# Retimed expert-query projections and routing windows for the first two token tiles

A Trainium2 kernel in raw Bass, reviewed for correctness before it was run.

## The reference

~~~python
import math
import jax, jax.numpy as jnp
from jax import lax
import numpy as np
D_MODEL = 1024
BATCH = 1
SEQ = 1024
DEPTH = 1
DEC_BATCH = 8
DEC_SEQ = 8
PAST_LEN = 8192
PAGE_SIZE = 128
D_LRU = D_MODEL // 2
LRU_HEADS = 8
LRU_HD = D_LRU // LRU_HEADS
LRU_CONV = 4
LRU_C = 8.0
D_SC = D_MODEL // 4
SC_CONV = 3
MEM_HEADS = 4
MEM_HD = (D_MODEL // 4) // MEM_HEADS
D_MEM = MEM_HEADS * MEM_HD
N_MEM = 256
D_MIX = D_LRU + D_SC + D_MEM
D_IN = 2 * D_LRU + 3 * D_SC + D_MEM
PEER_HEADS = 8
N_KEYS = 128
N_EXPERTS = N_KEYS * N_KEYS
PEER_DK = 256
PEER_TOPK = 16
PEER_BLOCK = 128
LN_EPS = 1e-5
RMS_EPS = 1e-6
DEEPNORM_ALPHA = (2.0 * DEPTH) ** 0.25
DEEPNORM_BETA = (8.0 * DEPTH) ** -0.25
kernel_name = 'hymba_rglru_shortconv_peer_step'
def _layernorm(x, g, b):
    xf = x.astype(jnp.float32)
    mu = jnp.mean(xf, axis=-1, keepdims=True)
    var = jnp.mean(jnp.square(xf - mu), axis=-1, keepdims=True)
    y = (xf - mu) * lax.rsqrt(var + LN_EPS) * g.astype(jnp.float32) + b.astype(jnp.float32)
    return y.astype(x.dtype)
def _rmsnorm(x, g):
    xf = x.astype(jnp.float32)
    y = xf * lax.rsqrt(jnp.mean(jnp.square(xf), axis=-1, keepdims=True) + RMS_EPS) * g.astype(jnp.float32)
    return y.astype(x.dtype)
def _causal_dwconv(x, buf, w):
    width = w.shape[0]
    s = x.shape[1]
    full = jnp.concatenate([buf.astype(x.dtype), x], axis=1)
    y = full[:, 0:s] * w[0]
    for k in range(1, width):
        y = y + full[:, k:k + s] * w[k]
    return y, full[:, full.shape[1] - (width - 1):]
def _linear_scan(a, b, h0):
    b = b.at[:, 0].add(a[:, 0] * h0)
    def comb(l, r):
        return (l[0] * r[0], r[0] * l[1] + r[1])
    _, h = lax.associative_scan(comb, (a, b), axis=1)
    return h
def _mem_kv(mem, w_mem_kv):
    bsz = mem.shape[0]
    kv = jnp.einsum('bmd,de->bme', mem, w_mem_kv)
    k, v = jnp.split(kv, 2, axis=-1)
    return (k.reshape(bsz, N_MEM, MEM_HEADS, MEM_HD), v.reshape(bsz, N_MEM, MEM_HEADS, MEM_HD))
def _mixer(x, mem_k, mem_v, lru_buf, h0, sc_buf, lp):
    bsz, s, _ = x.shape
    proj = jnp.einsum('bsd,de->bse', x, lp['w_in'])
    cuts = [D_LRU, 2 * D_LRU, 2 * D_LRU + D_SC, 2 * D_LRU + 2 * D_SC, 2 * D_LRU + 3 * D_SC]
    xl, gate, sc_b, sc_c, sc_x, q = jnp.split(proj, cuts, axis=-1)
    xc, new_lru_buf = _causal_dwconv(xl, lru_buf, lp['lru_conv_w'])
    xc = xc + lp['lru_conv_b']
    xh = xc.reshape(bsz, s, LRU_HEADS, LRU_HD)
    r = jax.nn.sigmoid(jnp.einsum('bshi,hij->bshj', xh, lp['w_rg_a']).reshape(bsz, s, D_LRU) + lp['b_rg_a'])
    i = jax.nn.sigmoid(jnp.einsum('bshi,hij->bshj', xh, lp['w_rg_x']).reshape(bsz, s, D_LRU) + lp['b_rg_x'])
    log_a = LRU_C * r.astype(jnp.float32) * jax.nn.log_sigmoid(lp['lru_lambda'].astype(jnp.float32))
    a = jnp.exp(log_a)
    bt = jnp.sqrt(-jnp.expm1(2.0 * log_a)) * (i * xc).astype(jnp.float32)
    h = _linear_scan(a, bt, h0.astype(jnp.float32))
    y_lru = h.astype(x.dtype) * jax.nn.gelu(gate, approximate=False)
    u, new_sc_buf = _causal_dwconv(sc_c * sc_x, sc_buf, lp['sc_conv_w'])
    y_sc = sc_b * u
    qh = q.reshape(bsz, s, MEM_HEADS, MEM_HD)
    sc = jnp.einsum('bshd,bmhd->bhsm', qh, mem_k).astype(jnp.float32) * (MEM_HD ** -0.5)
    p = jax.nn.softmax(sc, axis=-1).astype(x.dtype)
    y_mem = jnp.einsum('bhsm,bmhd->bshd', p, mem_v).reshape(bsz, s, D_MEM)
    y = jnp.concatenate([_rmsnorm(y_lru, lp['g_lru']), _rmsnorm(y_sc, lp['g_sc']), _rmsnorm(y_mem, lp['g_mem'])], axis=-1)
    out = jnp.einsum('bse,ed->bsd', y, lp['w_out'])
    return out, new_lru_buf, h[:, -1], new_sc_buf
def _peer(x, wq, keys, u_tab, v_tab):
    bsz, s, d = x.shape
    t = bsz * s
    n_blk = -(-t // PEER_BLOCK)
    xt = jnp.pad(x.reshape(t, d), ((0, n_blk * PEER_BLOCK - t), (0, 0))).reshape(n_blk, PEER_BLOCK, d)
    def block(xb):
        qb = jnp.einsum('td,de->te', xb, wq).reshape(PEER_BLOCK, PEER_HEADS, 2, PEER_DK // 2)
        sk = jnp.einsum('thpd,hpkd->thpk', qb, keys).astype(jnp.float32)
        v1, i1 = lax.top_k(sk[:, :, 0], PEER_TOPK)
        v2, i2 = lax.top_k(sk[:, :, 1], PEER_TOPK)
        cand = (v1[..., :, None] + v2[..., None, :]).reshape(PEER_BLOCK, PEER_HEADS, PEER_TOPK * PEER_TOPK)
        top_s, ci = lax.top_k(cand, PEER_TOPK)
        e = (jnp.take_along_axis(i1, ci // PEER_TOPK, axis=-1) * N_KEYS
             + jnp.take_along_axis(i2, ci % PEER_TOPK, axis=-1))
        g = jax.nn.softmax(top_s, axis=-1).astype(xb.dtype)
        act = jax.nn.gelu(jnp.einsum('td,thkd->thk', xb, u_tab[e]), approximate=False)
        return jnp.einsum('thk,thkd->td', g * act, v_tab[e])
    out = lax.map(block, xt).reshape(n_blk * PEER_BLOCK, d)[:t]
    return out.reshape(bsz, s, d)
def _layer(x, mem_k, mem_v, lru_buf, h0, sc_buf, lp):
    m, nb, nh, ns = _mixer(x, mem_k, mem_v, lru_buf, h0, sc_buf, lp)
    x = _layernorm(DEEPNORM_ALPHA * x + m, lp['ln1_g'], lp['ln1_b'])
    f = _peer(x, lp['peer_wq'], lp['peer_keys'], lp['peer_u'], lp['peer_v'])
    x = _layernorm(DEEPNORM_ALPHA * x + f, lp['ln2_g'], lp['ln2_b'])
    return x, nb, nh, ns
def setup_inputs(seed: int = 0) -> dict:
    key = jax.random.key(seed)
    ks = jax.random.split(key, 40)
    f32 = jnp.float32
    nrm = lambda k, shape, sc: jax.random.normal(k, shape, f32) * sc
    L = DEPTH
    u_lam = jax.random.uniform(ks[10], (L, D_LRU), f32, 0.9, 0.999)
    s_lam = u_lam ** (1.0 / LRU_C)
    lam = jnp.log(s_lam) - jnp.log1p(-s_lam)
    w_k = nrm(ks[13], (L, D_MODEL, D_MEM), D_MODEL ** -0.5)
    w_v = nrm(ks[14], (L, D_MODEL, D_MEM), DEEPNORM_BETA * D_MODEL ** -0.5)
    return {
        'x_prompt': nrm(ks[0], (BATCH, SEQ, D_MODEL), 1.0),
        'x_sample': nrm(ks[1], (DEC_BATCH, DEC_SEQ, D_MODEL), 1.0),
        'mem_prompt': nrm(ks[2], (BATCH, N_MEM, D_MODEL), 1.0),
        'cache_mem_k': nrm(ks[3], (L, DEC_BATCH, N_MEM, MEM_HEADS, MEM_HD), 1.0),
        'cache_mem_v': nrm(ks[4], (L, DEC_BATCH, N_MEM, MEM_HEADS, MEM_HD), DEEPNORM_BETA),
        'state_lru_conv': nrm(ks[5], (L, DEC_BATCH, LRU_CONV - 1, D_LRU), 1.0),
        'state_lru_h': nrm(ks[6], (L, DEC_BATCH, D_LRU), 0.5),
        'state_sc_conv': nrm(ks[7], (L, DEC_BATCH, SC_CONV - 1, D_SC), 1.0),
        'w_in': nrm(ks[8], (L, D_MODEL, D_IN), D_MODEL ** -0.5),
        'lru_conv_w': nrm(ks[9], (L, LRU_CONV, D_LRU), LRU_CONV ** -0.5),
        'lru_conv_b': nrm(ks[11], (L, D_LRU), 0.01),
        'w_rg_a': nrm(ks[12], (L, LRU_HEADS, LRU_HD, LRU_HD), LRU_HD ** -0.5),
        'b_rg_a': nrm(ks[15], (L, D_LRU), 0.01),
        'w_rg_x': nrm(ks[16], (L, LRU_HEADS, LRU_HD, LRU_HD), LRU_HD ** -0.5),
        'b_rg_x': nrm(ks[17], (L, D_LRU), 0.01),
        'lru_lambda': lam,
        'sc_conv_w': nrm(ks[18], (L, SC_CONV, D_SC), SC_CONV ** -0.5),
        'w_mem_kv': jnp.concatenate([w_k, w_v], axis=-1),
        'g_lru': 1.0 + nrm(ks[19], (L, D_LRU), 0.02),
        'g_sc': 1.0 + nrm(ks[20], (L, D_SC), 0.02),
        'g_mem': 1.0 + nrm(ks[21], (L, D_MEM), 0.02),
        'w_out': nrm(ks[22], (L, D_MIX, D_MODEL), DEEPNORM_BETA * D_MIX ** -0.5),
        'ln1_g': 1.0 + nrm(ks[23], (L, D_MODEL), 0.02),
        'ln1_b': nrm(ks[24], (L, D_MODEL), 0.02),
        'peer_wq': nrm(ks[25], (L, D_MODEL, PEER_HEADS * PEER_DK), D_MODEL ** -0.5),
        'peer_keys': nrm(ks[26], (L, PEER_HEADS, 2, N_KEYS, PEER_DK // 2), (PEER_DK // 2) ** -0.5),
        'peer_u': nrm(ks[27], (L, N_EXPERTS, D_MODEL), D_MODEL ** -0.5),
        'peer_v': nrm(ks[28], (L, N_EXPERTS, D_MODEL), DEEPNORM_BETA),
        'ln2_g': 1.0 + nrm(ks[29], (L, D_MODEL), 0.02),
        'ln2_b': nrm(ks[30], (L, D_MODEL), 0.02),
    }
def reference(x_prompt, x_sample, mem_prompt, cache_mem_k, cache_mem_v, state_lru_conv, state_lru_h,
              state_sc_conv, w_in, lru_conv_w, lru_conv_b, w_rg_a, b_rg_a, w_rg_x, b_rg_x, lru_lambda,
              sc_conv_w, w_mem_kv, g_lru, g_sc, g_mem, w_out, ln1_g, ln1_b, peer_wq, peer_keys, peer_u,
              peer_v, ln2_g, ln2_b):
    xp, xs = x_prompt, x_sample
    bsz = x_prompt.shape[0]
    mk_p, mv_p, lc_p, lh_p, sc_p, lc_s, lh_s, sc_s = [], [], [], [], [], [], [], []
    for l in range(DEPTH):
        lp = {'w_in': w_in[l], 'lru_conv_w': lru_conv_w[l], 'lru_conv_b': lru_conv_b[l],
              'w_rg_a': w_rg_a[l], 'b_rg_a': b_rg_a[l], 'w_rg_x': w_rg_x[l], 'b_rg_x': b_rg_x[l],
              'lru_lambda': lru_lambda[l], 'sc_conv_w': sc_conv_w[l], 'g_lru': g_lru[l], 'g_sc': g_sc[l],
              'g_mem': g_mem[l], 'w_out': w_out[l], 'ln1_g': ln1_g[l], 'ln1_b': ln1_b[l],
              'peer_wq': peer_wq[l], 'peer_keys': peer_keys[l], 'peer_u': peer_u[l], 'peer_v': peer_v[l],
              'ln2_g': ln2_g[l], 'ln2_b': ln2_b[l]}
        mk, mv = _mem_kv(mem_prompt, w_mem_kv[l])
        xp, nb, nh, ns = _layer(xp, mk, mv,
                                jnp.zeros((bsz, LRU_CONV - 1, D_LRU), xp.dtype),
                                jnp.zeros((bsz, D_LRU), jnp.float32),
                                jnp.zeros((bsz, SC_CONV - 1, D_SC), xp.dtype), lp)
        mk_p.append(mk); mv_p.append(mv); lc_p.append(nb); lh_p.append(nh); sc_p.append(ns)
        xs, nb, nh, ns = _layer(xs, cache_mem_k[l], cache_mem_v[l], state_lru_conv[l], state_lru_h[l],
                                state_sc_conv[l], lp)
        lc_s.append(nb); lh_s.append(nh); sc_s.append(ns)
    mem_k_prompt = jnp.stack(mk_p)
    mem_v_prompt = jnp.stack(mv_p)
    lru_conv_prompt = jnp.stack(lc_p)
    lru_h_prompt = jnp.stack(lh_p)
    sc_conv_prompt = jnp.stack(sc_p)
    lru_conv_sample = jnp.stack(lc_s)
    lru_h_sample = jnp.stack(lh_s)
    sc_conv_sample = jnp.stack(sc_s)
    return (xp, xs, mem_k_prompt, mem_v_prompt, lru_conv_prompt, lru_h_prompt, sc_conv_prompt,
            lru_conv_sample, lru_h_sample, sc_conv_sample)
_drawn_inputs = setup_inputs
def setup_inputs(seed=0):
    import zlib
    import numpy as np
    out = dict(_drawn_inputs(seed))
    spreads = {}
    factors = {'b_rg_a': 21.987,
     'b_rg_x': 6.535,
     'g_sc': 3.08,
     'g_mem': 3.0,
     'ln2_g': 8.544,
     'ln2_b': 8.103,
     'g_lru': 3.064}
    for name, (base, spread) in spreads.items():
        noise = np.random.default_rng([zlib.crc32(name.encode()), seed]).standard_normal(out[name].shape)
        drawn = base * np.exp(spread * noise) if base else spread * noise
        out[name] = __import__('jax').numpy.asarray(drawn.astype(out[name].dtype))
    for name, factor in factors.items():
        out[name] = (out[name] * factor).astype(out[name].dtype)
    return out
~~~

## The kernel before

This version passed the check below.

Parts that the change does not touch are left out, as marked.

~~~python
import numpy as np
import concourse.bass as bass
from concourse import mybir
F32 = mybir.dt.float32
U32 = mybir.dt.uint32
ALU = mybir.AluOpType
ACT = mybir.ActivationFunctionType
AX = mybir.AxisListType
P = 128
D = 1024
KD = D // P
SEQ, SB, SS = 1024, 8, 8
NS = SB * SS
NT = SEQ + NS
D_LRU, D_SC, D_MEM = 512, 256, 256
CL, CS, CM = D_LRU // P, D_SC // P, D_MEM // P
HD, MH, NM = 64, 4, 256
MC = NM // P
LRU_CONV, SC_CONV = 4, 3
PH, DK, NK, TOPK = 8, 128, 128, 16
SIDES = 2 * PH
TILES = SEQ // P
RING = 8
SETS = 4
COLS = 8
HALF = D // 2
WIN = 3
ALPHA = 2.0 ** 0.25
LN_EPS, RMS_EPS = 1e-5, 1e-6
LRU_C = 8.0
LOW = -3.0e38
PARAMS = [("conv_w", LRU_CONV * CL), ("conv_b", CL), ("b_a", CL), ("b_x", CL), ("lam", CL),
          ("sc_w", SC_CONV * CS), ("g", CL + CS + CM), ("h0", CL * SB)]
PCOL, NPAR = {}, 0
for _n, _w in PARAMS:
    PCOL[_n] = NPAR
    NPAR += _w
STATES = [("conv_p", CL * 3), ("h_p", CL), ("sc_p", CS * 2), ("conv_s", CL * SB * 3), ("h_s", CL * SB),
          ("sc_s", CS * SB * 2)]
SCOL, NST = {}, 0
for _n, _w in STATES:
    SCOL[_n] = NST
    NST += _w
GROUPS_OF = [(0, c, m, hs) for h0 in (0, 4) for ms, each in (((0, 1), 2), ((2, 3), 4))
             for hs in (list(range(h, h + each)) for h in range(h0, h0 + 4, each)) for m in ms for c in range(4)] + \
            [(t, c, m, list(range(PH if t < TILES else 4))) for t in range(1, TILES + 1) for m in range(4)
             for c in range(4)]
SLOT = [(t, c, m, h, g, i) for g, (t, c, m, hs) in enumerate(GROUPS_OF) for i, h in enumerate(hs)]
NSLOT = len(SLOT)
TILE_END = [max(n for n in range(NSLOT) if SLOT[n][0] == t) + 1 for t in range(TILES + 1)]
SIDE_END = [max(n for n in range(NSLOT) if SLOT[n][0] == t and SLOT[n][1] < 2) + 1 for t in range(TILES)]
UNIT = [(t, k) for t in range(TILES + 1) for k in range(4 if t < TILES else 2)]
NUNIT = len(UNIT)
def window(u):
    t, k = UNIT[u]
    if t == 0:
        return ((None, 0), (None, 0), (34, 15), (49, 15))[k]
    if t == 1:
        return 64 + 16 * k, 16
    if t == 3:
        return 320 + 16 * k, 16
    return 128 * (t - 1) + 32 * k, 32
AT = {window(u)[0]: u for u in range(1, NUNIT) if window(u)[0] is not None}
BLOCKS = [(0, 384, 384, 3), (384, 384, 384, 3), (768, 256, 320, 3)]
LEAD = -200
BASE = [LEAD, 80, 368]
LRU = [x for c in range(CL) for x in (("lx", c), ("lg", c))]
SC = [x for i in range(CS) for x in (("sx", i), ("sb", i), ("sC", i))]
PROJ0 = [("lx", 0), ("qp", 0), ("lx", 1), ("qp", 1), ("lg", 0), ("lx", 2), ("lg", 1), ("lx", 3),
         ("lg", 2), ("sx", 0), ("sb", 0), ("sC", 0), ("lg", 3), ("sb", 1), ("sx", 1), ("sC", 1)]
PROJ1 = [("qp", 0), ("qp", 1)] + [x for c in range(3) for x in (LRU[2 * c], LRU[2 * c + 1], SC[c])] + LRU[6:] + SC[3:]
PROJ = [PROJ0, PROJ1, PROJ1]
IS_PROJ = set(PROJ0)
W_COL = {("lx", c): c for c in range(CL)}
W_COL.update({("lg", c): CL + c for c in range(CL)})
W_COL.update({("sb", i): 2 * CL + i for i in range(CS)})
W_COL.update({("sC", i): 2 * CL + CS + i for i in range(CS)})
W_COL.update({("sx", i): 2 * CL + 2 * CS + i for i in range(CS)})
W_COL.update({("qp", i): 2 * CL + 3 * CS + i for i in range(CM)})
GROUPS = [(2, [6, 7], D_MEM), (0, [0, 1, 2, 3], D_LRU), (1, [4, 5], D_SC)]
ROUNDS = [6, 6, 4]
G_MEM, G_LRU, G_SC = 0, 1, 2
PLAN = {"pe": [], "act": [], "dve": [], "sp": []}
def stored(t):
    return t in (0, 2, 4, 5)
def stores(i, t):
    return 16 * sum(stored(v) for v in range(i, t + 1, 3))
def put(eng, step, b, name, arg=0):
    PLAN[eng].append((step, b, name, arg))
def plan_norm(b, ti, x):
    for half in range(2):
        put("dve", x + half / 2, b, "ls", (ti, half))
    put("dve", x + 1, b, "l1", ti)
    put("act", x + 3, b, "dv", ti)
    for half in range(2):
        put("dve", x + 4 + half / 2, b, "l2", (ti, half))
def plan_later_block(b):
    o = BASE[b]
    put("sp", o - 6, b, "xT")
    put("sp", o + 150, b, "ln")
    for i, (name, c) in enumerate(PROJ[b]):
        put("pe", o + 8 * i, b, "half", (name, c))
        put("pe", o + 8 * i + 4, b, name, c)
        put("act", o + 8 * i + (6 if i < 14 else 7), b, name, c)
    for c in range(CL):
        x = o + 16 + 24 * c
        put("dve", x + 9, b, "cv", c)
        put("pe", x + 15, b, "gr", c)
        put("act", x + 15, b, "sr", c)
        put("pe", x + 15, b, "gi", c)
        put("act", x + 15, b, "si", c)
        put("act", x + 16, b, "ta", c)
        put("dve", x + 18, b, "ra", c)
        put("dve", x + 20, b, "rc", c)
        put("act", x + 23, b, "sd", c)
        put("dve", x + 25, b, "re", c)
    put("dve", o + 89, b, "sh", 0)
    put("dve", o + 128, b, "sh", 1)
    def attend(r, x):
        put("dve", x + 1, b, "mx", r)
        put("act", x + 2, b, "ex", r)
        put("dve", x + 3, b, "nz", r)
        put("pe", x + 5, b, "at", r)
        put("act", x + 6, b, "tc", r)
    for r in range(ROUNDS[b]):
        x = o + 18 + 16 * r
        put("pe", x, b, "as", r)
        attend(r, x)
        put("pe", x + 8, b, "av", r)
        put("dve", x + 9, b, "ty", r)
    x = o + 140
    if b == 2:
        put("dve", o + 15, b, "q2")
        for i in range(4):
            put("pe", o + 78 + 8 * i, b, "ss", i)
            put("pe", o + 114 + 8 * i, b, "sv", i)
        put("act", o + 104, b, "cs")
        put("pe", o + 106, b, "sr4")
        attend(ROUNDS[b], o + 106)
        put("dve", o + 139, b, "ty", ROUNDS[b])
        x = o + 150
    for g, at, no in ((G_LRU, 116.5, 120), (G_MEM, 118 if b == 1 else 142, 124 if b == 1 else 145), (G_SC, 133, 136)):
        for k in GROUPS[g][1]:
            put("act", o + int(at) - 1, b, "sq", (k, 1))
        put("pe", o + at, b, "nm", (g, 1))
        put("act", o + int(at) + (3 if g == G_LRU else 2), b, "rm", (g, 1))
        put("dve", o + no, b, "no", (g, 1))
    for half in range(2):
        for kp in range(4):
            put("pe", x + 28 * half + 6 * kp, b, "oq", (half, kp))
        for ti in range(3):
            put("act", x + 28 * half + 24, b, "z", (ti, half))
    x += 56
    for i in range(4):
        put("pe", x - 2 + i, b, "lb", (1, i))
        put("act", x - 1 + i, b, "lb", (1, i))
    if b == 1:
        for i in range(4):
            at = o + 29 + (0, 2.5, 16, 18.5)[i]
            put("pe", at, b, "lb", (2, i))
            put("act", int(at) + 1, b, "lb", (2, i))
    for ti in range(3):
        plan_norm(b, ti, x + 6 * ti)
        if stored(3 * b + ti):
            put("sp", x + 6 * ti + 6, b, "s1", ti)
        else:
            put("act", x + 14 if b == 1 else x + 6 * ti + 9, b, "ro", ti)
        for hh in range(2):
            put("pe", x + 6 * ti + 6 + hh, b, "xt", (ti, hh))
            put("act", x + 6 * ti + 7 + hh, b, "xe", (ti, hh))
    plan_queries(b, x + 21, 4)
def plan_queries(b, x, each):
    for side in range(SIDES if b else SIDES // 2):
        put("pe", x + each * side, b, "wq", side)
        put("act", x + each * (side + 1), b, "we", side)
FIRST_PE = """
    half.lx.0 lx.0 half.qp.0 half.lx.1 gr.0 lx.1 gi.0 qp.0 kv.0 kv.1 half.qp.1 gr.1 kt.0 kt.1 qp.1 gi.1
    half.lg.0 as.0 lg.0 half.lx.2 lx.2 as.1 half.lg.1 gr.2 at.0 half.lx.3 lg.1 lx.3 half.lg.2 gi.2 lg.2
    av.0 half.sx.0 sx.0 half.sb.0 half.sC.0 at.1 sb.0 gr.3 sC.0 gi.3 as.2 half.lg.3 lg.3 av.1 half.sb.1
    sb.1 half.sx.1 nm.1.0 sx.1 nm.0.0 half.sC.1 sC.1 oa.0.0 nm.2.0 oa.0.1 ob.0.1 ob.0.0 at.2 nm.1.1 av.2
    as.3 nm.2.1 xt.0.0 xt.0.1 w0.0 w0.1 at.3 w0.2 av.3 as.4 w0.3 as.5 K0.0 at.4 w0.4 av.4 at.5 w0.5 av.5 R0
    w0.6 nm.0.1 w0.7 S0.0 K0.1 op.1.0 op.2.0
    """
FIRST_ACT = """
    lx.0 sr.0 si.0 lx.1 qp.0 ta.0 kk.0 sr.1 kk.1 qp.1 si.1 ta.1 lg.0 lx.2 ex.0 sd.0 lg.1 sr.2 sd.1 ex.1
    tc.0 lx.3 si.2 lg.2 sx.0 ta.2 sd.2 sr.3 sb.0 si.3 sC.0 tc.1 ta.3 sd.3 lg.3 sq.0.0 sq.1.0 sq.2.0
    sq.3.0 sb.1 rm.1.0 sq.6.0 sq.7.0 sq.4.1 sq.0.1 rm.0.0 sx.1 sq.4.0 ex.2 sC.1 sq.5.0 rm.2.0 sq.1.1
    sq.2.1 sq.5.1 sq.3.1 tc.2 dv.0 rm.1.1 rm.2.1 xe.0.0 xe.0.1 ex.3 tc.3 w0.0 w0.1 w0.2 ex.4 w0.3 tc.4 ex.5
    tc.5 w0.4 sq.6.1 w0.5 sq.7.1 E0.0 w0.6 rm.0.1 C0 w0.7 G0.0
    """
FIRST_DVE = """
    cv.0 cv.1 ra.0 rc.0 kc.0 kc.1 mx.0 cv.2 nz.0 mx.1 re.0 ra.1 rc.1 nz.1 ty.0 cv.3 re.1 ra.2 rc.2 re.2
    ra.3 rc.3 sh.0 re.3 mx.2 ty.1 no.0.0 no.1.0 sh.1 nz.2 no.2.0 z.0.1 ls.0.1 z.0.0 ls.0.0 l1.0 l2.0.0
    l2.0.1 ty.2 mx.3 nz.3 no.1.1 no.2.1 ty.3 mx.4 nz.4 mx.5 T0.0.0 ty.4 nz.5 T0.0.1 ty.5 T0.0.2 I0.0 no.0.1
    T0.1.0
    """
def plan_first_block():
    at = {}
    for eng, table in (("pe", FIRST_PE), ("act", FIRST_ACT), ("dve", FIRST_DVE)):
        for i, token in enumerate(table.split()):
            name, *arg = token.split(".")
            if name == "half":
                arg = (arg[0], int(arg[1]))
            else:
                arg = tuple(int(a) for a in arg)
                arg = arg if len(arg) > 1 else arg[0] if arg else 0
            put(eng, LEAD + i, 0, name, arg)
            if eng == "pe":
                at[name, arg] = LEAD + i
    put("sp", LEAD - 6, 0, "xT")
    put("sp", at["kt", 1], 0, "kvo")
    for ti in range(3):
        put("sp", at["sC", CS - 1] + 1, 0, "zx", ti)
    put("sp", at["xt", (0, 1)], 0, "s1", 0)
    put("sp", at["w0", 3], 0, "b0")
    put("dve", 0, 0, "T0", (1, 1))
    put("act", 1, 0, "E0", 1)
    put("dve", 1, 0, "z", (1, 0))
    put("dve", 2, 0, "z", (2, 0))
    put("pe", 3, 0, "op", (1, 1))
    put("dve", 3, 0, "T0", (1, 2))
    put("pe", 5, 0, "S0", 1)
    put("dve", 6, 0, "I0", 1)
    put("act", 7, 0, "G0", 1)
    put("dve", 6, 0, "z", (1, 1))
    put("pe", 7, 0, "op", (2, 1))
    put("dve", 10, 0, "z", (2, 1))
    for ti in (1, 2):
        x = (7, 12)[ti - 1]
        plan_norm(0, ti, x)
        for hh in range(2):
            put("pe", x + 8 - ti + hh, 0, "xt", (ti, hh))
            put("act", x + 9 - ti + hh, 0, "xe", (ti, hh))
        if stored(ti):
            put("sp", int(x) + 6, 0, "s1", ti)
        else:
            put("act", x + 10, 0, "ro", ti)
    for side in range(8, SIDES):
        put("pe", 21 + 3 * (side - 8), 0, "wa", side)
        put("act", 21 + 3 * (side - 8) + 3, 0, "wa", side)
    plan_queries(0, 46, 4)
plan_first_block()
plan_later_block(1)
plan_later_block(2)
for _e in ("pe", "act", "dve"):
    PLAN[_e].sort(key=lambda x: x[0])
STREAMED = {"oq", "wq", "w0", "wa", "ss", "sv"} | {n for n, _ in IS_PROJ}
_began = {(b, *a): s for s, b, n, a in PLAN["pe"] if n == "half"}
W_USE = sorted([(_began.get((b, n, a), s), b, n, a) for s, b, n, a in PLAN["pe"] if n in STREAMED],
               key=lambda x: x[0])
for _i in range(len(W_USE)):
    PLAN["sp"].append((LEAD - 1 if _i < WIN else W_USE[_i - WIN + 1][0], W_USE[_i][1], "win", _i))
PLAN["sp"].sort(key=lambda x: x[0])
W_AT = {(b, n, a): i for i, (_, b, n, a) in enumerate(W_USE)}
APART = {"half", "ls", "K0", "T0", "E0", "S0", "I0", "G0", "R0", "C0"}
DONE = {e: {} for e in ("pe", "act", "dve")}
for _e in DONE:
    for _s, _b, _n, _a in PLAN[_e]:
        if _n not in APART:
            DONE[_e][(_b, _n, _a)] = len(DONE[_e]) + 1
PE_PACE = {"half": 0.5, "oq": 1, "wq": 0.5, "w0": 0.25, "wa": 0.33, "xt": 0.25, "nm": 0.25, "ss": 0.25, "sv": 0.25}
PE_PACE.update({n: 0.5 for n, _ in IS_PROJ})
DVE_PACE = {"ls": 0, "l1": 0, "ra": 1, "no": 1, "mx": 0, "nz": 0, "ty": 0, "q2": 0}
def stepper(entries, run, pace):
    state = [0, None, 0.0]
    def advance(n):
        while True:
            if state[1] is None:
                if state[0] == len(entries) or entries[state[0]][0] > n:
                    return
                s, b, name, arg = entries[state[0]]
                state[1], state[2] = run(b, name, arg), max(s, n)
            if state[2] > n:
                return
            if next(state[1], "end") == "end":
                state[0], state[1] = state[0] + 1, None
            elif n >= 0:
                state[2] += pace(*entries[state[0]][1:3])
    return advance
class Carver:
    def __init__(self, arena, at):
        self.arena, self.at = arena, at
    def take(self, cols):
        a = self.arena[:, self.at:self.at + cols]
        self.at += cols
        return a
class Chain:
    def __init__(self, eng, sem):
        self.eng, self.sem, self.n = eng, sem, 0
    def did(self, ins):
        ins.then_inc(self.sem, 1)
        self.n += 1
        return self.n
    def wait(self):
        self.eng.wait_ge(self.sem, self.n)
    def link(self, ins):
        self.did(ins)
        self.wait()
def build(nc, A, O):
    ctx = []
    def sem(name):
        s = nc.semaphore(name)
        ctx.append(s)
        return s.__enter__()
    def sb(name, shape, dt=F32):
        t = nc.sbuf_tensor(name, shape, dt)
        ctx.append(t)
        return t.__enter__()
    TM = 392
    a = Carver(sb("arena", [P, 50552])[:, :], 0)
    ring = [a.take(2 * D) for _ in range(RING)]
    r = Carver(a.arena, 0)
    memT = r.take(KD * NM).rearrange("p (k t) -> p k t", k=KD)
    wkv = r.take(KD * 2 * D_MEM).rearrange("p (k n) -> p k n", k=KD)
    kvst = r.take(MC * 2 * D_MEM).rearrange("p (m n) -> p m n", m=MC)
    zone1 = a.take(KD * 384)
    zone2 = a.take(KD * 384)
    win = [a.take(D) for _ in range(WIN)]
    temps = a.take(15 * TM)
    xl, scx, scb, scc, xc0, xc1, gg0, gg1, gg2, rb, ib0, ib1, db, ab, qb = (
        temps[:, i * TM:(i + 1) * TM] for i in range(15))
    xc, gg, ib = [xc0, xc1], [gg0, gg1, gg2], [ib0, ib1]
    cx = xl
    z_all = [[zone[:, i * D:(i + 1) * D] for i in range(3)] for zone in (zone1, temps, temps)]
    turned = [temps[:, 3 * D + i * HALF:3 * D + (i + 1) * HALF] for i in range(2)]
    queries = a.take(3 * 4 * 4 * P)
    q_all = queries.rearrange("p (t k f) -> p t k f", t=3, k=4)
    prob = [q_all[:, 0, i, :] for i in range(2)]
    probT = [q_all[:, 0, 2 + i, :] for i in range(2)]
    st_s = probT[1]
    qT = a.take(CM * 384).rearrange("p (c t) -> p c t", c=CM)
    kT = a.take(CM * NM).rearrange("p (c m) -> p c m", c=CM)
    vv = a.take(MC * D_MEM).rearrange("p (m n) -> p m n", m=MC)
    wrg_v = a.take(CL * 2 * P).rearrange("p (c g m) -> p c g m", c=CL, g=2)
    q2 = a.take(CM * SB * 2 * SS).rearrange("p (c b g t) -> p c b g t", c=CM, b=SB, g=2)
    ln1 = q_all[:, 1, :, :].rearrange("p k f -> p (k f)").rearrange("p (i n) -> p i n", i=2)
    ln2 = a.take(2 * D).rearrange("p (i n) -> p i n", i=2)
    keysT = a.take(SIDES * NK)
    onehot = a.take(4 * TOPK * TOPK)
    cand, scr = onehot[:, 0:512], onehot[:, 512:768]
    x1b = [a.take(D) for _ in range(2)]
    w_out = [ring[RING - 2][:, 0:D], ring[RING - 2][:, D:], ring[RING - 1][:, 0:D], ring[RING - 1][:, D:],
             queries[:, 8 * 4 * P:10 * 4 * P], queries[:, 10 * 4 * P:], ln2[:, 0, :], ln2[:, 1, :]]
    xrep = [a.take(D) for _ in range(2)]
    sel = a.take(4 * P + 4 * 32)
    sel_s = sel[:, 0:4 * P].rearrange("p (m q) -> p m q", m=4)
    masks = sel[:, 4 * P:].rearrange("p (m q) -> p m q", m=4)
    assert a.at <= 50552, a.at
    consts = sb("consts", [P, 2 * P + TOPK])
    ident, ones = (consts[:, i * P:(i + 1) * P] for i in range(2))
    iota16 = consts[:, 2 * P:2 * P + TOPK]
    par = sb("par", [P, NPAR])
    hb = sb("hb", [P, 11 * CL])
    st = sb("st", [P, NST])
    scst = sb("scst", [P, CS * SB * 2])
    cvst = sb("cvst", [P, CL * SB * 3])
    small = sb("small", [P, 64])
    eps = sb("eps", [P, 2])
    alpha_i = sb("alpha_i", [P, P])
    bst = sb("bst", [P, 6])
    bsr = sb("bsr", [P, 12])
    mv = sb("mv", [P, 4])
    mvr = sb("mvr", [P, 4])
    bst1 = sb("bst1", [P, 12])
    mv1 = sb("mv1", [P, 4])
    carry = sb("carry", [P, CL * 3])
    carry2 = sb("carry2", [P, CS * 2])
    hcar = sb("hcar", [P, CL])
    val = sb("val", [P, 4 * TOPK])
    idx = sb("idx", [P, 4 * TOPK], U32)
    idxf = sb("idxf", [P, 4 * TOPK])
    top = sb("top", [P, 2 * TOPK])
    ci = sb("ci", [P, 2 * TOPK], U32)
    ch = sb("ch", [P, 4 * TOPK], U32)
    ef = sb("ef", [P, 4 * TOPK])
    eg = sb("eg", [P, 4 * 3 * TOPK])
    eg4 = eg[:, :].rearrange("p (w h z k) -> p w h z k", w=2, h=2, z=3)
    den = sb("den", [P, 4])
    idxT = [sb(f"idxT{i}", [P, 4 * 32], U32) for i in range(2)]
    gT = [sb(f"gT{i}", [P, 4 * 32]) for i in range(2)]
    acts = sb("acts", [P, COLS])
    gel = sb("gel", [P, COLS])
    gated = [sb(f"gated{i}", [P, 32]) for i in range(SETS)]
    wset = [sb(f"wset{i}", [P, 32]) for i in range(SETS)]
    pt = nc.psum_tensor("ps", [P, 8 * 512], F32)
    ctx.append(pt)
    ps = pt.__enter__()
    bank = [ps[:, i * 512:(i + 1) * 512] for i in range(8)]
    MB = [2, 4, 5]
    kbank, xr, ybank = bank[3], ps[:, 6 * 512:8 * 512], ps[:, 0:D]
    scores = {u: bank[1] if u == 1 else kbank for u in range(NUNIT)}
    ld = {k: sem("ld_" + k) for k in ("consts", "par", "cvst", "scst", "wrg", "memT", "wkv", "ln", "ln2", "wout", "keys",
                                      "sel", "xT0", "xT1")}
    ld_win = [sem(f"ld_win{i}") for i in range(WIN)]
    ld_zx = [sem(f"ld_zx{i}") for i in range(3)]
    ld_x1b = [sem(f"ld_x1b{i}") for i in range(2)]
    st_kv, st_state, st_y = sem("st_kv"), sem("st_state"), sem("st_y")
    st_x1 = [sem(f"st_x1_{i}") for i in range(3)]
    stage = {"pe": sem("pe_stage"), "act": sem("act_stage"), "dve": sem("dve_stage")}
    sq_mm, alpha_ready, prep_done, uexp_done, dve_c = sem("sq_mm"), sem("alpha_ready"), sem("prep_done"), sem("uexp_done"), sem("dve_chain")
    k_mm, r_in, r_exp, e_ready, g_ready, sel_mm, idx_ready, gT_ready = (
        sem("k_mm"), sem("r_in"), sem("r_exp"), sem("e_ready"), sem("g_ready"), sem("sel_mm"), sem("idx_ready"),
        sem("gT_ready"))
    gath = [sem(f"gath{i}") for i in range(RING)]
    xr_mm, xr_cp, dots, gelus, weights, sets, used, res_done = (
        sem("xr_mm"), sem("xr_cp"), sem("dots"), sem("gelus"), sem("weights"), sem("sets"), sem("used"),
        sem("res_done"))
    yo_ready, v2_done, sd2_done = sem("yo_ready"), sem("v2_done"), sem("sd2_done")
    def x1_half(t, hf):
        if t < 6:
            return x1b[t % 2][:, hf * HALF:(hf + 1) * HALF]
# ... lines 412 to 424 left out
    def parts(buf, halo, b):
        n_ = BLOCKS[b][1]
        if b < 2:
            return buf[:, 0:halo + n_], None
        s_ = buf[:, halo + n_:halo + n_ + SB * (halo + SS)].rearrange("p (s t) -> p s t", s=SB)
        return buf[:, 0:halo + n_], s_
# ... lines 431 to 446 left out
    def last_query(b):
        return "wq", (SIDES // 2 if b == 0 else SIDES) - 1
    def quad(t, c):
        return (c if t < TILES else c % 2), ((c + 2) % 4 if t < TILES else c % 2 + 2)
# ... lines 451 to 454 left out
    P_SUB, P_GATE = 13, 17
    SECOND, FINISH = 8, 21
# ... lines 457 to 467 left out
    def _(sp):
        HP = P // 2
        def load(name, dst, src):
            sp.dma_start(dst, src).then_inc(ld[name] if isinstance(name, str) else name, 16)
        def weight(i):
            _, b, name, arg = W_USE[i]
            dst = win[i % WIN]
            after(sp, "pe", *W_USE[i - WIN][1:])
            if name == "oq":
                src = A["w_outs"][arg[0] * 4 + arg[1]]
            elif name in ("wq", "w0", "wa"):
                src = A["wq"][arg]
            elif name == "ss":
                dst = dst.rearrange("p (b c m) -> p b c m", b=2, c=CM)
                src = A["ckT"][:, 2 * arg:2 * arg + 2]
            elif name == "sv":
                dst = dst.rearrange("p (b c m) -> p b c m", b=2, c=MC)
                src = A["cv"][:, 2 * arg:2 * arg + 2]
# ... lines 486 to 502 left out
        def run(b, name, arg):
            if name == "xT":
                if b:
                    after(sp, "pe", b - 1, *(("xt", (2, 1)) if b == 1 else ("oq", (1, 3))))
                    if b == 1:
                        for i in (0, 2):
# ... lines 509 to 582 left out
    def _(pool):
        for n in range(NSLOT):
# ... lines 585 to 595 left out
            pool.indirect_dma_start(
                out=ring[n % RING], out_offset=None, in_=A["uv"],
                in_offset=bass.IndirectOffsetOnAxis(ap=idxT[t % 2][:, col:col + 1], axis=0))\
                .then_inc(gath[n % RING], 16)
    @block.tensor
    def _(pe):
# ... lines 602 to 620 left out
        def run(b, name, arg):
# ... lines 622 to 671 left out
            elif name == "av":
# ... lines 673 to 682 left out
                yield
            elif name == "ss":
                o_ = claim(MB[2], "act", b, "cs") if arg == 0 else bank[MB[2]]
                after(pe, "dve", b, "q2")
# ... lines 687 to 696 left out
            elif name == "sr4":
# ... lines 698 to 702 left out
                yield
            elif name == "sv":
                o_ = claim(MB[2], "dve", b, "ty", ROUNDS[b]) if arg == 0 else bank[MB[2]]
                after(pe, "act", b, "tc", ROUNDS[b])
# ... lines 707 to 709 left out
                for bb in range(2):
# ... lines 711 to 716 left out
                    yield
            elif name == "nm":
                g, part = arg
                lo, hi = span(b, part)
# ... lines 721 to 728 left out
            elif name in ("op", "oa", "ob"):
# ... lines 730 to 747 left out
                yield
            elif name == "oq":
                half, kp = arg
                if kp == 0:
# ... lines 752 to 757 left out
                for k2 in range(2):
                    k = 2 * kp + k2
                    for ti in range(3):
# ... lines 761 to 776 left out
                        yield
            elif name == "xt":
                ti, hh = arg
                after(pe, "dve", b, "l2", arg)
                k = 6 + hh if (b, ti) == (0, 0) else MB[(2 * ti + hh) % 3]
                o_ = claim(k, "act", b, "xe", arg)
                for i in range(4):
# ... lines 784 to 788 left out
                    yield
            elif name in ("w0", "wa", "wq"):
                lo, hi = (0, P) if name == "w0" else (P, n_) if (b, name) == (0, "wq") else (0, n_)
                o_ = claim(MB[arg % 3], "act", b, "we" if name == "wq" else name, arg)
                after(pe, "act", b, "xe", (0 if name == "w0" else 2, 1))
                w_ = landed(b, name, arg).rearrange("p (k m) -> p k m", k=KD)
                for k in range(KD):
# ... lines 796 to 820 left out
        def keyscores(u):
            t, k = UNIT[u]
            b = min(t // 3, 2)
            for kk in ([k] if t < TILES else [k, k + 2]):
                after(pe, "act", b, "we" if b or (t and kk < 2) else "w0" if kk < 2 else "wa", 4 * kk + 3)
            pe.wait_ge(ld["keys"], 16)
            if u == 1:
# ... lines 828 to 890 left out
        sqb = {6: xc0, 7: xc1, 0: gg0, 1: gg1, 2: gg2, 3: rb, 4: ib0, 5: ib1}
        mix = stepper(PLAN["pe"], run, lambda b, name: 0.33 if (b, name) == (0, "wq") else PE_PACE.get(name, 0))
        for v in range(LEAD, 0):
            mix(v)
# ... lines 895 to 912 left out
    def _(act):
        A_ = nc.scalar.activation
        sqb = {6: xc0, 7: xc1, 0: gg0, 1: gg1, 2: gg2, 3: rb, 4: ib0, 5: ib1}
        rmsbuf = [qb, db, ab]
        HP = P // 2
        def past_block(b):
            after(act, "dve", b - 1, "sh", CS - 1)
            for g in range(3):
                after(act, "pe", b - 1, "nm", (g, 1))
                after(act, "dve", b - 1, "no", (g, 1))
            if b == 1:
                act.wait_ge(k_mm, scored(0, 1))
            else:
                after(act, "pe", b - 1, "xt", (2, 1))
                for i in range(3):
                    act.wait_ge(st_x1[i], stores(i, 5))
        def run(b, name, arg):
# ... lines 930 to 997 left out
            elif name == "cs":
                after(act, "pe", b, "ss", 3)
                after(act, "pe", b, "av", 3)
                ins = A_(st_s, bank[MB[2]], ACT.Copy)
# ... lines 1002 to 1010 left out
            elif name == "rm":
                after(act, "pe", b, "nm", arg)
                g, part = arg
                lo, hi = span(b, part)
                ins = A_(rmsbuf[g][:, lo:hi], bank[nbank(b, g)][:, 0:hi - lo], ACT.Sqrt,
                         scale=1.0 / GROUPS[g][2], bias=eps[:, 0:1])
            elif name == "z":
                ti, half = arg
                after(act, "pe", b, "oq", (half, 3))
                ins = A_(z_all[b][ti][:, half * HALF:(half + 1) * HALF], bank[MB[ti]], ACT.Copy)
            elif name == "dv":
                after(act, "dve", b, "l1", arg)
                ins = A_(mv1[:, 2:3], mv1[:, 1:2], ACT.Sqrt, bias=eps[:, 1:2])
            elif name == "xe":
                ti, hh = arg
                after(act, "pe", b, "xt", arg)
                k = 6 + hh if (b, ti) == (0, 0) else MB[(2 * ti + hh) % 3]
                w_ = min(P, n_ - ti * P)
                ins = A_(x8(zone2, b)[:, 4 * hh:4 * hh + 4, ti * P:ti * P + w_],
                         bank[k].rearrange("p (k t) -> p k t", k=4)[:, :, 0:w_], ACT.Copy)
            elif name == "w0":
                k, si = arg // 4, arg % 4
                if arg == 0:
                    after(act, "dve", b, "sh", CS - 1)
                after(act, "pe", b, "w0", arg)
                ins = A_(q_of(0, k)[:, si * P:(si + 1) * P], bank[MB[arg % 3]][:, 0:P], ACT.Copy)
            elif name in ("wa", "we"):
                k, si = arg // 4, arg % 4
                after(act, "pe", b, "wq" if name == "we" else name, arg)
                if b and si == 0:
                    act.wait_ge(k_mm, scored(3 * b - 1, k))
# ... lines 1042 to 1047 left out
            elif name == "ro":
                t, z_ = 3 * b + arg, z_all[b][arg]
                after(act, "dve", b, "l2", (arg, 1))
                if t == TILES:
                    after(act, "pe", b, "xt", (arg, 1))
                    ins = A_(z_[HP:P, 0:HALF], z_[HP:P, HALF:], ACT.Copy)
                else:
# ... lines 1055 to 1129 left out
    def _(dve):
        V = nc.vector
# ... lines 1132 to 1141 left out
        H = [hb[:, i * CL:(i + 1) * CL] for i in range(11)]
        V.scalar_tensor_tensor(H[0], lam, -1.0, lam, ALU.mult, ALU.min).then_inc(prep_done, 1)
        dve.wait_ge(uexp_done, 1)
        link(V.tensor_scalar(H[2], H[1], 2.0, None, ALU.add))
        link(V.reciprocal(H[3], H[2]))
        link(V.tensor_tensor(H[2], H[1], H[3], ALU.mult))
        link(V.tensor_tensor(H[3], H[2], H[2], ALU.mult))
        link(V.tensor_scalar(H[4], H[3], 1.0 / 17, 1.0 / 15, ALU.mult, ALU.add))
        for j in (13, 11, 9, 7, 5, 3, 1):
            link(V.tensor_tensor(H[5], H[4], H[3], ALU.mult))
            link(V.tensor_scalar(H[4], H[5], 1.0 / j, None, ALU.add))
        link(V.tensor_tensor(H[5], H[4], H[2], ALU.mult))
        link(V.tensor_scalar(H[6], lam, -LRU_C / 2, 0.0, ALU.mult, ALU.max))
        link(V.scalar_tensor_tensor(H[7], H[5], LRU_C, H[6], ALU.mult, ALU.add))
        did(V.tensor_scalar(H[8], H[7], 0.5, None, ALU.mult))
        for i, name in ((9, "b_a"), (10, "b_x")):
            did(V.tensor_scalar(H[i], par[:, PCOL[name]:PCOL[name] + CL], 0.5, None, ALU.mult))
        chain.wait()
        dve.nop().then_inc(prep_done, 1)
# ... lines 1161 to 1171 left out
        def taps(out_, buf, halo, w_name, c_, bias, b):
            n0, n_ = BLOCKS[b][1], cols(b)
            bp, bs_ = parts(buf, halo, b)
            for j in range(halo + 1):
# ... lines 1176 to 1179 left out
                for o_, x_ in sides:
                    if j == 0 and bias is None:
                        did(V.tensor_scalar(o_, x_, wj, None, ALU.mult))
                    elif j == 0:
                        did(V.tensor_scalar(o_, x_, wj, bias, ALU.mult, ALU.add))
# ... lines 1185 to 1188 left out
        def run(b, name, arg):
# ... lines 1190 to 1219 left out
            elif name == "ra":
                after(dve, "act", b, "ta", arg)
                link(V.tensor_scalar(db[:, 0:n_], rb[:, 0:n_], 1.0, None, ALU.add))
                yield
                did(V.reciprocal(ab[:, 0:n_], db[:, 0:n_]))
# ... lines 1225 to 1263 left out
            elif name == "sh":
# ... lines 1265 to 1286 left out
                y_ = y[:, CL + arg, :]
                for _ in taps(y_, cx, 2, "sc_w", arg, None, b):
                    yield
                did(V.tensor_tensor(y_, y_, scb[:, 0:n_], ALU.mult))
                yield
                finished()
            elif name == "mx":
# ... lines 1294 to 1298 left out
                link(V.tensor_reduce(small[:, o:o + 2], bank[abank(b, arg)].rearrange("p (h m) -> p h m", h=2),
                                     AX.X, ALU.max))
                V.tensor_scalar(small[:, o + 4:o + 6], small[:, o:o + 2], -HD ** -0.5, None, ALU.mult)\
                    .then_inc(stage["dve"], 1)
                yield
            elif name == "nz":
# ... lines 1305 to 1307 left out
                for i in range(2):
                    pr = prob[arg % 2][:, i * NM:(i + 1) * NM]
                    did(V.tensor_scalar(pr, pr, small[:, o + 12 + i:o + 13 + i], None, ALU.mult))
                finished()
                yield
            elif name == "ty":
# ... lines 1314 to 1320 left out
                else:
                    after(dve, "pe", b, "sv", 3)
                    out_ = bank[MB[2]][:, 0:CM * 2 * NS].rearrange("p (h g n) -> p h g n", h=CM, g=2)
                    for g in range(2):
# ... lines 1325 to 1404 left out
        def route(u):
# ... lines 1406 to 1424 left out
            ci3 = ci[:, :].rearrange("p (h k) -> p h k", h=2)
            did(V.tensor_scalar(ch4[:, :, 0, :], ci3, 4, None, ALU.logical_shift_right))
            did(V.tensor_scalar(ch4[:, :, 1, :], ci3, TOPK - 1, None, ALU.bitwise_and))
            t3 = top[:, :].rearrange("p (h k) -> p h k", h=2)
            e3 = eg4[:, 1, :, 1, :]
# ... lines 1430 to 1459 left out
        HP = P // 2
# ... lines 1461 to 1515 left out
        for n in range(NSLOT):
# ... lines 1517 to 1530 left out
            elif t >= 1 and n - TILE_END[t - 1] >= FINISH:
                if n - TILE_END[t - 1] != FINISH + 1:
                    next(closing, None)
            if n in AT:
                u = AT[n]
                pieces = route(u)
            elif u:
                at = n - window(u)[0]
                if at >= 2:
                    for _ in range(per(u)):
                        next(pieces, None)
                if at == sel_step(u) + 1:
                    copy_idx(u)
# ... lines 1544 to 1546 left out
    for x in reversed(ctx):
        x.__exit__(None, None, None)
INPUTS = ["consts", "sel", "par", "cvst", "scst", "wrg", "memT", "wkv", "w_in", "xT", "w_outs", "ln", "ckT", "cv", "x_tok",
          "wq", "keys", "uv"]
def kernel(**inp):
    import concourse.bacc as bacc
# ... lines 1553 to 1572 left out
    consts = np.concatenate([np.eye(P), np.ones((P, P)), np.tile(np.arange(TOPK), (P, 1))], axis=1).astype(np.float32)
    row, m4, j8, c32 = np.arange(P), np.arange(4), np.arange(P) // TOPK, np.arange(32)
    sel_s = (row % 32)[:, None, None] == (4 * j8)[None, None, :] + m4[None, :, None]
    masks = c32[None, None, :] == (4 * j8)[:, None, None] + m4[None, :, None]
    sel = np.concatenate([sel_s.reshape(P, -1), masks.reshape(P, -1)], axis=1).astype(np.float32)
    w_in = i["w_in"][0].reshape(KD, P, -1, P).transpose(2, 1, 0, 3).reshape(-1, P, D)
    ck = i["cache_mem_k"][0].reshape(SB, NM, CM, P).transpose(3, 0, 2, 1)
    cv = i["cache_mem_v"][0].reshape(SB, MC, P, D_MEM).transpose(2, 0, 1, 3)
    wq = i["peer_wq"][0].reshape(KD, P, SIDES, DK).transpose(2, 1, 0, 3).reshape(SIDES, P, D)
    w_outs = i["w_out"][0].reshape(KD // 2, 2, P, 2, HALF).transpose(3, 0, 2, 1, 4).reshape(KD, P, D)
    keys = i["peer_keys"][0].reshape(SIDES, NK, DK).transpose(2, 0, 1)
    arrays = {
# ... lines 1585 to 1589 left out
        "ckT": ck, "cv": cv, "x_tok": x_tok.reshape(TILES + 1, P, D),
        "wq": wq, "keys": keys.reshape(P, -1),
        "uv": np.concatenate([i["peer_u"][0], i["peer_v"][0]], axis=1),
    }
    nc = bacc.Bacc("TRN2", target_bir_lowering=False, num_devices=1)
    A, feeds = {}, {}
    for name in INPUTS:
        arr = np.ascontiguousarray(arrays[name], dtype=np.float32)
        feeds["in_" + name] = arr
        A[name] = nc.dram_tensor("in_" + name, arr.shape, F32, kind="ExternalInput").ap()
    O = {}
    for name, shape in (("kv", (NM, 2 * D_MEM)), ("states", (P, NST)), ("y", (NT, D))):
        O[name] = nc.dram_tensor("out_" + name, shape, F32, kind="ExternalOutput").ap()
    O["x1"] = nc.dram_tensor("scratch_x1", ((TILES + 1) * P, D), F32).ap()
# ... lines 1604 to 1611 left out
    return (
        y[:SEQ].reshape(1, SEQ, D), y[SEQ:SEQ + NS].reshape(SB, SS, D),
        kv[:, :D_MEM].reshape(1, 1, NM, MH, HD), kv[:, D_MEM:].reshape(1, 1, NM, MH, HD),
        state("conv_p", CL, 3)[None, None], state("h_p", CL, 1)[None], state("sc_p", CS, 2)[None, None],
        state("conv_s", CL, SB, 3)[None], state("h_s", CL, SB)[None], state("sc_s", CS, SB, 2)[None])
~~~

## The change

The change spreads block 0's second-half query projections (`wa`) over four slot steps each instead of three. The PE pace follows at 0.5, so fewer of these 384-column matmuls crowd each step of the gather loop. The remaining first-half queries (`wq`) move to step 54 with a spacing of three. The routing windows of tile 0's last two units and tile 1's four units change so that each still opens after its queries are evacuated, and tile 1's last unit still opens at 112.

~~~diff
--- before.py
+++ after.py
@@ -53,11 +53,11 @@
 NUNIT = len(UNIT)
 def window(u):
     t, k = UNIT[u]
     if t == 0:
-        return ((None, 0), (None, 0), (34, 15), (49, 15))[k]
+        return ((None, 0), (None, 0), (38, 15), (54, 15))[k]
     if t == 1:
-        return 64 + 16 * k, 16
+        return 67 + 15 * k, 15
     if t == 3:
         return 320 + 16 * k, 16
     return 128 * (t - 1) + 32 * k, 32
 AT = {window(u)[0]: u for u in range(1, NUNIT) if window(u)[0] is not None}
@@ -235,11 +235,11 @@
             put("sp", int(x) + 6, 0, "s1", ti)
         else:
             put("act", x + 10, 0, "ro", ti)
     for side in range(8, SIDES):
-        put("pe", 21 + 3 * (side - 8), 0, "wa", side)
-        put("act", 21 + 3 * (side - 8) + 3, 0, "wa", side)
-    plan_queries(0, 46, 4)
+        put("pe", 21 + 4 * (side - 8), 0, "wa", side)
+        put("act", 21 + 4 * (side - 8) + 4, 0, "wa", side)
+    plan_queries(0, 54, 3)
 plan_first_block()
 plan_later_block(1)
 plan_later_block(2)
 for _e in ("pe", "act", "dve"):
@@ -257,9 +257,9 @@
 for _e in DONE:
     for _s, _b, _n, _a in PLAN[_e]:
         if _n not in APART:
             DONE[_e][(_b, _n, _a)] = len(DONE[_e]) + 1
-PE_PACE = {"half": 0.5, "oq": 1, "wq": 0.5, "w0": 0.25, "wa": 0.33, "xt": 0.25, "nm": 0.25, "ss": 0.25, "sv": 0.25}
+PE_PACE = {"half": 0.5, "oq": 1, "wq": 0.5, "w0": 0.25, "wa": 0.5, "xt": 0.25, "nm": 0.25, "ss": 0.25, "sv": 0.25}
 PE_PACE.update({n: 0.5 for n, _ in IS_PROJ})
 DVE_PACE = {"ls": 0, "l1": 0, "ra": 1, "no": 1, "mx": 0, "nz": 0, "ty": 0, "q2": 0}
 def stepper(entries, run, pace):
     state = [0, None, 0.0]
~~~

## The check

The check is the build for the chip, then a run in the instruction-level simulator with its race detector on. The run must end, and the outputs must be finite and agree with the reference within bounds. The ways it can end:

A. it passes
B. a data race: two accesses to the same memory (SBUF, PSUM or DRAM) that nothing orders, a PSUM bank conflict among them
C. a semaphore race: a wait that different increments can meet, or an increment or clear that is not ordered with a wait and can change what the wait sees
D. deadlock or hang: instructions wait on each other for ever, whether the build finds the cycle, the simulator stops, or the run times out
E. NaN or inf turns up in an output or on the way
F. wrong values: finite, but they differ from the reference by more than the check allows
G. a read of memory that was never written or still holds another tile's data, or an access out of bounds
H. the build refuses the kernel: no space, an operand or instruction that the hardware rules do not allow, or a check of the builder such as low-precision accumulation
I. the chip stops the program with an error

## The review, before the run

**Plan order.** Between steps 21 and 78 only block 0's `wa` and `wq` entries move.
- On PE, `wa` is now at 21..49 and `wq` at 54..75. `xt` (2,1) at 19 stays before them and block 1's first `half` at 80 stays after.
- On ACT, `wa` is at 25..53 and `we` at 57..78. `ro` at 17 is before them and block 1's first entry at 86 after.
- The sorted order is unchanged, so every `DONE` count, every `after()` target and every `W_USE` index is the same.
- SP order also holds. The first `qp` weight goes from 70 to 72, `xT` stays at 74, and the second `qp` weight goes from 74 to 75. At the old tie, the stable sort already put `xT` first.

**Pacing against ACT.**
- `wa` at 0.5 per yield: one matmul at s, two at each of s+1 to s+3, the eighth at s+4. ACT's `wa` is at s+4. The old 0.33 pace put the eighth at s+3 with ACT at s+3, so the relation is the same.
- `wq` in block 0 runs at 0.33 through the lambda. Its eighth matmul falls at s+3 and ACT is now at s+3. One step of slack is gone, but this is the relation `wa` had in the passing version. The chain does not drift, because each entry ends exactly where the next begins.

**Key scores against queries.**

| unit | evacuated at (ACT) | window |
|---|---|---|
| 2 | `wa` 11 at 37 | 38 |
| 3 | `wa` 15 at 53 | 54 |
| 4 | `we` 3 at 66 | 67 |
| 5 | `we` 7 at 78 | 82 |

The smallest offset is 1. Unit 2 had that offset before (33, 34), so PE does not wait on an ACT entry whose own matmuls come later.

**Indices against gathers.** Tile 0 needs heads 4,5 from slot 64 and heads 6,7 from slot 80. Even with eight-deep prefetch the demand falls at steps 56 and 72. Units 2 and 3 start at 38 and 54, early enough. Tile 1 touches all heads from slot 128. Its last unit still opens at 112 and its window ends at 127, before unit 8 at 128.

**Buffers.**
- `win` slots are released by the same `after(sp, "pe", *W_USE[i - WIN][1:])`.
- Banks 2, 4 and 5 go through `claim` in unchanged order.
- Query columns that overlay `ln1` and `w_out` are overwritten only after `xe` (2,1) and the `op` matmuls, as before.
- `idxT` and `gT` alternate by tile, so tiles 0 and 1 do not collide.
- Shapes, dtypes and numerics do not change.

**Least trusted: unit 3's window.** It says `(54, 15)`, but unit 4 opens at 67, so unit 3 gets offsets 0..12, two fewer than any window before. When `n in AT`, DVE rebinds `u` and `pieces`. Leftover pieces would be dropped, and `if at == sel_step(u) + 1: copy_idx(u)` is an equality that could be missed.

From the visible code, pieces start at offset 2. If `per(u)` is 2 for short windows, offsets 2..12 give 22 pieces. `P_SUB` is 13 and `P_GATE` is 17, so the gate piece falls near offset 10. The selection would then be at about 11 and `copy_idx` at 12, the last offset available. That fits exactly.

The bodies of `per` and `sel_step`, and ACT's step for copying the gates, are not shown. If either copy sits at offset 13, it is skipped for unit 3. The next key scores, or the Pool's wait for unit 3's indices, would then probably never be satisfied, which is a hang. A skipped copy could otherwise leave index columns unwritten.

The other new windows have 15 or 16 steps, and 15 already worked for units 2 and 3. The start at 67 follows from keeping unit 7 at 112 with a spacing of 15, and from `we` 3 at 66. This suggests the 13-step remainder was accepted knowingly, but no visible line proves it.

Chances: A 62%, B 4%, C 1%, D 25%, E 1%, F 3%, G 3%, H 1%, I 0%.

Forecast: A.

## The result

The version deadlocked.

~~~text
DeadlockException: Deadlock detected!
simulate(): machine quiescent with 10 timeline(s) still parked — deadlock:
  core 0 I-14394: parked on SemWait { wait: SyncWait { sync_type: semaphore, id: 152, ant_name: Some("xr_mm"), wait_mode: sem_ge_imm, wait_value: Some(28), wait_reg: None }, receive_overhead_ns: 4 }
  core 0 I-166: parked on SemWait { wait: SyncWait { sync_type: semaphore, id: 128, ant_name: Some("pe_stage"), wait_mode: sem_ge_imm, wait_value: Some(87), wait_reg: None }, receive_overhead_ns: 0 }
  core 0 I-24615: parked on SemWait { wait: SyncWait { sync_type: semaphore, id: 136, ant_name: Some("k_mm"), wait_mode: sem_ge_imm, wait_value: Some(5), wait_reg: None }, receive_overhead_ns: 7 }
  core 0 I-24617: parked on DeviceAcquire { device: Engine { engine: DVE, component: WAIT_STAGE }, role: OTHER, parts: DeviceParts { mask: 65535, mode: 0 } }
  core 0 I-24618: parked on DeviceAcquire { device: Engine { engine: DVE, component: WAIT_STAGE }, role: OTHER, parts: DeviceParts { mask: 65535, mode: 0 } }
  core 0 I-24620: parked on DeviceAcquire { device: Engine { engine: DVE, component: WAIT_STAGE }, role: OTHER, parts: DeviceParts { mask: 65535, mode: 0 } }
  core 0 I-24622: parked on DeviceAcquire { device: Engine { engine: DVE, component: WAIT_STAGE }, role: OTHER, parts: DeviceParts { mask: 65535, mode: 0 } }
  core 0 I-24625: parked on DeviceAcquire { device: Engine { engine: DVE, component: WAIT_STAGE }, role: OTHER, parts: DeviceParts { mask: 65535, mode: 0 } }
  core 0 I-7072: parked on SemWait { wait: SyncWait { sync_type: semaphore, id: 142, ant_name: Some("idx_ready"), wait_mode: sem_ge_imm, wait_value: Some(4), wait_reg: None }, receive_overhead_ns: 12 }
  core 0 I-783: parked on SemWait { wait: SyncWait { sync_type: semaphore, id: 158, ant_name: Some("used"), wait_mode: sem_ge_imm, wait_value: Some(67), wait_reg: None }, receive_overhead_ns: 8 }
  Core 0: PE waits for DVE, DVE waits for PE.
  Core 0: PE is stuck at I-7072 (EventSemaphore, just before kernel.py:835): idx_ready (Sem142) is 3 and must be >= 4. DVE I-24726 (TensorCopy, kernel.py:1459) would add 1, but comes 75 instructions after I-24615, where DVE is stuck; 29 more instructions would add to it.
  Core 0: DVE is stuck at I-24615 (Max, kernel.py:1397): k_mm (Sem136) is 4 and must be >= 5. PE I-7076 (Matmult, kernel.py:835) would add 1, but comes 4 instructions after I-7072, where PE is stuck; 29 more instructions would add to it.
[cut]
~~~

## The repair

A later version passed the same check. Against the failing version:

~~~diff
--- before.py
+++ after.py
@@ -1,9 +1,10 @@
+import math
 import numpy as np
 import concourse.bass as bass
 from concourse import mybir
 F32 = mybir.dt.float32
 U32 = mybir.dt.uint32
 ALU = mybir.AluOpType
 ACT = mybir.ActivationFunctionType
 AX = mybir.AxisListType
 P = 128
@@ -48,19 +49,19 @@
 SLOT = [(t, c, m, h, g, i) for g, (t, c, m, hs) in enumerate(GROUPS_OF) for i, h in enumerate(hs)]
 NSLOT = len(SLOT)
 TILE_END = [max(n for n in range(NSLOT) if SLOT[n][0] == t) + 1 for t in range(TILES + 1)]
 SIDE_END = [max(n for n in range(NSLOT) if SLOT[n][0] == t and SLOT[n][1] < 2) + 1 for t in range(TILES)]
 UNIT = [(t, k) for t in range(TILES + 1) for k in range(4 if t < TILES else 2)]
 NUNIT = len(UNIT)
 def window(u):
     t, k = UNIT[u]
     if t == 0:
-        return ((None, 0), (None, 0), (38, 15), (54, 15))[k]
+        return ((None, 0), (None, 0), (37, 15), (52, 15))[k]
     if t == 1:
         return 67 + 15 * k, 15
     if t == 3:
         return 320 + 16 * k, 16
     return 128 * (t - 1) + 32 * k, 32
 AT = {window(u)[0]: u for u in range(1, NUNIT) if window(u)[0] is not None}
 BLOCKS = [(0, 384, 384, 3), (384, 384, 384, 3), (768, 256, 320, 3)]
 LEAD = -200
 BASE = [LEAD, 80, 368]
@@ -230,20 +231,20 @@
         plan_norm(0, ti, x)
         for hh in range(2):
             put("pe", x + 8 - ti + hh, 0, "xt", (ti, hh))
             put("act", x + 9 - ti + hh, 0, "xe", (ti, hh))
         if stored(ti):
             put("sp", int(x) + 6, 0, "s1", ti)
         else:
             put("act", x + 10, 0, "ro", ti)
     for side in range(8, SIDES):
-        put("pe", 21 + 4 * (side - 8), 0, "wa", side)
-        put("act", 21 + 4 * (side - 8) + 4, 0, "wa", side)
+        put("pe", 21 + 3.75 * (side - 8), 0, "wa", side)
+        put("act", math.ceil(21 + 3.75 * (side - 8) + 3.75), 0, "wa", side)
     plan_queries(0, 54, 3)
 plan_first_block()
 plan_later_block(1)
 plan_later_block(2)
 for _e in ("pe", "act", "dve"):
     PLAN[_e].sort(key=lambda x: x[0])
 STREAMED = {"oq", "wq", "w0", "wa", "ss", "sv"} | {n for n, _ in IS_PROJ}
 _began = {(b, *a): s for s, b, n, a in PLAN["pe"] if n == "half"}
 W_USE = sorted([(_began.get((b, n, a), s), b, n, a) for s, b, n, a in PLAN["pe"] if n in STREAMED],
@@ -252,19 +253,19 @@
     PLAN["sp"].append((LEAD - 1 if _i < WIN else W_USE[_i - WIN + 1][0], W_USE[_i][1], "win", _i))
 PLAN["sp"].sort(key=lambda x: x[0])
 W_AT = {(b, n, a): i for i, (_, b, n, a) in enumerate(W_USE)}
 APART = {"half", "ls", "K0", "T0", "E0", "S0", "I0", "G0", "R0", "C0"}
 DONE = {e: {} for e in ("pe", "act", "dve")}
 for _e in DONE:
     for _s, _b, _n, _a in PLAN[_e]:
         if _n not in APART:
             DONE[_e][(_b, _n, _a)] = len(DONE[_e]) + 1
-PE_PACE = {"half": 0.5, "oq": 1, "wq": 0.5, "w0": 0.25, "wa": 0.5, "xt": 0.25, "nm": 0.25, "ss": 0.25, "sv": 0.25}
+PE_PACE = {"half": 0.5, "oq": 1, "wq": 0.5, "w0": 0.25, "wa": 0.37, "xt": 0.25, "nm": 0.25, "ss": 0.25, "sv": 0.25}
 PE_PACE.update({n: 0.5 for n, _ in IS_PROJ})
 DVE_PACE = {"ls": 0, "l1": 0, "ra": 1, "no": 1, "mx": 0, "nz": 0, "ty": 0, "q2": 0}
 def stepper(entries, run, pace):
     state = [0, None, 0.0]
     def advance(n):
         while True:
             if state[1] is None:
                 if state[0] == len(entries) or entries[state[0]][0] > n:
                     return
~~~

## Which parts matter

Each of these was run through the same check:

- only the part of the repair at lines 1 to 1 (from `import numpy as np`) of the failing version: deadlocked, as before
- only the part of the repair at lines 57 to 57 (from `return ((None, 0), (None, 0), (38, 15), (54, 15))[k]`) of the failing version: deadlocked, as before
- only the part of the repair at lines 261 to 261 (from `PE_PACE = {"half": 0.5, "oq": 1, "wq": 0.5, "w0": 0.25, "wa": 0.5, "xt`) of the failing version: deadlocked, as before
- the repair without its part at lines 57 to 57 (from `return ((None, 0), (None, 0), (38, 15), (54, 15))[k]`) of the failing version: deadlocked, as before
- the repair without its part at lines 239 to 240 (from `put("pe", 21 + 4 * (side - 8), 0, "wa", side)`) of the failing version: deadlocked, as before
- the repair without its part at lines 261 to 261 (from `PE_PACE = {"half": 0.5, "oq": 1, "wq": 0.5, "w0": 0.25, "wa": 0.5, "xt`) of the failing version: deadlocked, as before

## Why

**The fault.** `window(u)` opens unit 3 at slot 54 with length 15, from `(54, 15)`. It opens unit 4 at slot 67, from `return 67 + 15 * k, 15`. Unit 3 is laid out for slots 54 to 68 but owns only 54 to 66, which is 13 steps at offsets 0 to 12.

At slot 67 the Vector loop takes `if n in AT:`, sets `u = AT[n]` and replaces `pieces`. After that, `if at == sel_step(u) + 1:` is evaluated for unit 4. If unit 3's copy was due at offset 13 or later, `copy_idx(3)` is never emitted.

**The message.**
- `k_mm` is 4, and DVE's `Max` needs 5. With one increment per unit, units 0 to 3 are scored and DVE is starting to route unit 4.
- `idx_ready` is 3 at that point, although DVE has already left unit 3's window. One copy is missing.
- The totals agree. `NUNIT` is 8 × 4 + 2 = 34. On `k_mm`, 4 done + 1 named + 29 more = 34. On `idx_ready`, 3 + 1 + 29 = 33.

In PE's order, the wait I-7072 for `idx_ready` ≥ 4 stands four instructions before the matmul I-7076 that would raise `k_mm` to 5. In DVE's order, `Max` I-24615, which needs `k_mm` ≥ 5, stands 75 instructions before the copy I-24726 that would raise `idx_ready` to 4.

PE was meant to be released by unit 3's copy. The next copy in DVE's stream lies behind unit 4's scores, so PE waits for DVE and DVE waits for PE. The other parked instructions are consistent with waiting behind these two.

**The repair.** The line that removes this fault is `(37, 15), (52, 15)`. Unit 3 now has 67 − 52 = 15 steps and unit 2 has 52 − 37 = 15, so no window overlaps the next. The repair without this line deadlocked.

That line alone also deadlocked. `keyscores` for unit 3 waits for ACT's `wa` 15. If the scores are issued at the window's first slot, as the one-step offsets suggest, a reason can be counted at unit 3:

| `wa` spacing, pace | eighth `wa` 15 matmul | ACT's `wa` 15 | unit 3 opens |
|---|---|---|---|
| 4, 0.5 (window line alone) | step 53 | 53 | 52 |
| 4, 0.37 (without lines 239–240) | 52 | 53 | 52 |
| 3.75, 0.5 (without line 261) | 53, after drift | 51 | 52 |
| 3.75, 0.37 (full repair) | 51 | 51 | 52 |

In the third row, each entry takes 8 × 0.5 = 4 steps, so the 3.75 starts slip back to a spacing of 4. The last matmul then follows the key scores that depend on it. Each of the first three rows deadlocked. Only the last has both the matmuls and ACT's entry before step 52.

The import on line 1 serves only `math.ceil`. Alone it changed nothing, and the repair without it was not run. This is a cure: every planned copy is emitted and the query work precedes its scores. The `plan_queries(0, 54, 3)` move and tile 1's start at 67 stay in the passing version.

**Not settled.** The printed parts do not show whether the copy falls at offset 13 or 14. They also do not show where the partial repairs stopped, since only a deadlock is reported for them.

## On a chip

It would hang on a chip too: both waits are in the built instruction streams, and neither engine can reach the increment the other needs. This rests on the tool's report of the two streams and on the Trainium skill's page "Debugging Trainium Hangs", which lists an unsatisfiable set of semaphore waits as a cause of kernel hangs.

## The review in hindsight

The review named the cause and then chose A. It pointed at unit 3's 13 steps, at the rebinding of `u` and `pieces`, and at the equality test that `copy_idx` depends on. It also said that a skipped copy would probably be a hang.

The step that went wrong is "The selection would then be at about 11 and `copy_idx` at 12, the last offset available", closed with "That fits exactly." The place of the copy was assumed. The bodies of `per` and `sel_step` are left out, so no exact offset could be read, but a guess was used to weaken the suspicion.

The overlap that the review itself noted was the stronger evidence. `window` returns a length as well as a start, and 54 + 15 = 69 exceeds 67. Units 2 and 4 to 7 all end by the next start, and unit 3 is the only overlap that the change creates. No slot window in the passing version was below 15 steps.

"This suggests the 13-step remainder was accepted knowingly" took the look of intent as evidence.

The run does not contradict the rest as far as it went. It reached four key scores, in agreement with the table of evacuations against windows.

## What to carry to other kernels

When a hand-laid schedule moves, check for every unit that its start plus its declared length does not exceed the next unit's start. A step that fires on an equal offset is silently dropped when its window is cut short of that offset, and the missing semaphore increment can show up on another engine. Compare the total of increments with the number of units: here 33 against 34 gave the skipped copy away. Moving a window earlier also moves its consumer, so recheck that the producing matmuls, with their pace and drift, still come first.
